# A change to a kernel

A Trainium2 kernel in Tile. Each change is traced through the code before it is run; then its result is given, and at the end why.

## The inputs

From the reference program:

~~~python
D_MODEL = 1024
BATCH = 1
SEQ = 1024
DEPTH = 2
N_EVEN = (DEPTH + 1) // 2
N_ODD = DEPTH // 2
ALPHA = (2 * DEPTH) ** 0.25
BETA = (8 * DEPTH) ** -0.25
LN_EPS = 1e-5
SC_WIDTH = D_MODEL
SC_KERNEL = 3
SSM_INNER = D_MODEL
SSM_HEADDIM = 64
SSM_HEADS = SSM_INNER // SSM_HEADDIM
SSM_GROUPS = 2
SSM_STATE = 128
SSM_CONV = 4
SSM_CHUNK = 128
SSM_XBC = SSM_INNER + 2 * SSM_GROUPS * SSM_STATE
MIX0_IN = 3 * SC_WIDTH + SSM_INNER + SSM_XBC + SSM_HEADS
MIX0_OUT = SC_WIDTH + SSM_INNER
FOX_HEADS = 16
FOX_HEADDIM = D_MODEL // FOX_HEADS
FOX_WIDTH = FOX_HEADS * FOX_HEADDIM
FOX_IN = 3 * FOX_WIDTH + FOX_HEADS
FOX_BLOCK = 128
D_FF = 2816
FFN_KERNEL = 3
kernel_name = 'hybrid_sconv_ssd_fox_deepnorm'
~~~

The reference program's inputs, by name, type and shape:

~~~text
x: float32 [1, 1024, 1024]
sc_ssm_w_in: float32 [1, 1024, 5648]
sc_conv_w: float32 [1, 3, 1024]
ssm_conv_w: float32 [1, 4, 1536]
ssm_conv_b: float32 [1, 1536]
ssm_dt_bias: float32 [1, 16]
ssm_a_log: float32 [1, 16]
ssm_d: float32 [1, 16]
ssm_norm_g: float32 [1, 1024]
sc_ssm_w_out: float32 [1, 2048, 1024]
fox_w_in: float32 [1, 1024, 3088]
fox_b_f: float32 [1, 16]
fox_w_out: float32 [1, 1024, 1024]
ffn_w_up: float32 [2, 1024, 5632]
ffn_conv_w: float32 [2, 3, 5632]
ffn_conv_b: float32 [2, 5632]
ffn_w_down: float32 [2, 2816, 1024]
ln_mix_g: float32 [2, 1024]
ln_mix_b: float32 [2, 1024]
ln_ffn_g: float32 [2, 1024]
ln_ffn_b: float32 [2, 1024]
~~~

## The kernel

This version passes the check below. Parts that the changes do not touch are left out, as marked.

~~~python
import math
from contextlib import ExitStack
from itertools import chain
import concourse.bass as bass
import concourse.tile as tile
from concourse import mybir
from concourse._compat import with_exitstack
from concourse.masks import make_identity
F32 = mybir.dt.float32
F32R = mybir.dt.float32r
BF16 = mybir.dt.bfloat16
AF = mybir.ActivationFunctionType
ALU = mybir.AluOpType
PSUM = bass.MemoryType.PSUM
DRAM = bass.MemoryType.DRAM
P = 128
L = 1024
D = 1024
NT = L // P
KD = D // P
NH = 16
DFF = 2816
NFF = DFF // P
ALPHA = 4.0 ** 0.25
EPS = 1e-5
MASKED = 1e38
LAG, VLAG = 2, 4
XLAG = 2
LEAD = 12
FILL, FILL7 = 36, 72
class Ring:
    def __init__(self, places):
        self.places, self.n = list(places), -1
    def __call__(self):
        self.n += 1
        return self.places[self.n % len(self.places)]
class Net:
    def __init__(self, ctx, tc, io):
        self.ctx, self.tc, self.nc, self.io = ctx, tc, tc.nc, io
        pool = lambda name, **k: ctx.enter_context(tc.tile_pool(name=name, **k))
        self.const = pool("const", bufs=1)
        self.xp = pool("xT", bufs=1)
        self.wp = pool("w", bufs=1)
        self.ps = pool("ps", bufs=1, space=PSUM)
        self.mm_next, self.after, self.late = 0, [], []
        self.low_engine = self.nc.vector
        self.dr = pool("dr", bufs=1, space=DRAM)
        self.small = pool("small", bufs=4)
        self.consts()
    def mm_ps(self):
        n, self.mm_next = self.mm_next, (self.mm_next + 1) % 3
        return self.ps.tile([P, L], F32, tag=f"mm{n}", name="mm")
    def sm_ps(self):
        return self.ps.tile([P, 512], F32, tag="sm", name="sm", bufs=2)
    def consts(self):
        nc, c, io = self.nc, self.const, self.io
        self.ident = c.tile([P, P], F32, name="ident")
        make_identity(nc, self.ident)
        self.tri = c.tile([P, P], F32, name="tri")
        nc.gpsimd.memset(self.tri, 1.0)
        nc.gpsimd.affine_select(out=self.tri, in_=self.tri, compare_op=ALU.is_ge, fill=0.0,
                                base=0, pattern=[[1, P]], channel_multiplier=-1)
        self.ones = c.tile([P, P], F32, name="ones")
        nc.gpsimd.memset(self.ones, 1.0)
        self.nhalf = c.tile([P, 16], F32, name="nhalf")
        nc.gpsimd.memset(self.nhalf, -0.5)
    def params(self):
        nc, c, io = self.nc, self.const, self.io
        def load(name, shape, src):
            t = c.tile(shape, F32, name=name)
            nc.sync.dma_start(t, src)
            return t
        self.ffn_cw = load("ffn_cw", [P, 2, 44, 3], io["ffn_conv_w"])
        self.ffn_cb = load("ffn_cb", [P, 2, 44], io["ffn_conv_b"])
        self.sc_cw = load("sc_cw", [P, 8, 3], io["sc_conv_w"])
        self.ssm_cw = load("ssm_cw", [P, 12, 4], io["ssm_conv_w"])
# ... lines 77 to 82 left out
        self.b_f = load("b_f", [P, NH], row(io["fox_b_f"]))
    def split(self, high, low, src, engine=None):
        self.nc.scalar.copy(high, src)
        (engine or self.nc.vector).tensor_sub(low, src, high.bitcast(F32))
    def raw(self, src):
        t = self.wp.tile([P, D], F32, tag="wraw", name="wraw", bufs=2)
        self.nc.sync.dma_start(t, src)
        return t
    def weight(self, src, into=None):
        h, l = into or [self.wp.tile([P, D], F32R, tag=t, name=t, bufs=2) for t in ("wh", "wl")]
        self.split(h, l, self.raw(src), self.low_engine)
        return h, l
    def pair(self, pool, tag, bufs):
        return [pool.tile([P, D], F32R, tag=tag + x, name=tag + x, bufs=bufs) for x in "hl"]
    def new_xT(self):
        self.xh = self.xp.tile([P, KD, L], F32R, tag="xh", name="xh")
        self.xl = self.xp.tile([P, KD, L], F32R, tag="xl", name="xl")
        self.fresh = 2
    def project(self, *srcs):
        nc = self.nc
        ws = [src if isinstance(src, (tuple, list)) else self.weight(src) for src in srcs]
        ps = [self.mm_ps() for _ in srcs]
        steps = [(half, k, t, n) for k in range(KD) for t in range(len(srcs)) for n in range(3) for half in range(2)]
        if self.fresh > 0:
            self.fresh -= len(srcs)
            steps.sort(key=lambda s: s[0])
        for half, k, t, n in steps:
            if half:
                while self.after:
                    self.after.pop(0)()
            h, l = ws[t]
            w, x = ((h, self.xh), (h, self.xl), (l, self.xh))[n]
            hs = slice(half * 512, half * 512 + 512)
            nc.tensor.matmul(ps[t][:, hs], lhsT=w[:, k * P:(k + 1) * P], rhs=x[:, k, hs],
                             start=(k == 0 and n == 0), stop=(k == KD - 1 and n == 2))
        return ps if len(srcs) > 1 else ps[0]
    def conv(self, out, ps, w, bias=None):
        nc = self.nc
        K = w.shape[-1]
        if bias is None:
            nc.scalar.activation(out, ps, AF.Copy, scale=w[:, K - 1:K])
        else:
            nc.scalar.activation(out, ps, AF.Identity, scale=w[:, K - 1:K], bias=bias)
        for s in range(1, K):
            nc.vector.scalar_tensor_tensor(out=out[:, s:], in0=ps[:, :L - s], scalar=w[:, K - 1 - s:K - s],
                                           in1=out[:, s:], op0=ALU.mult, op1=ALU.add)
    def big(self, pool, n, name, dtype=F32):
        return pool.tile([P, 2, L], dtype, tag=f"{pool.name}{n}", name=name)
    def two(self, *a):
        t = self.big(*a)
        return [t[:, 0, :], t[:, 1, :]]
    def new_combinations(self):
        flat = [self.xp.tile([P, KD, L], F32R, tag=t, name=t).rearrange("p k l -> p (k l)") for t in ("xh", "xl")]
        at = [f[:, n * 2048:(n + 1) * 2048] for f in flat for n in range(4)]
        at += [self.big(self.xe, n, "xc", F32R).rearrange("p k l -> p (k l)") for n in range(6)]
        at = [a.rearrange("p (k l) -> p k l", k=4) for a in at]
        self.xc = [(at[2 * m], at[2 * m + 1]) for m in range(7)]
    def to_xc(self, m, i, half):
        ps = self.sm_ps()
        for k in range(4):
            self.nc.tensor.transpose(ps[:, k * P:(k + 1) * P], half[:, k * P:(k + 1) * P], self.ident)
        ts = slice(i % 4 * P, i % 4 * P + P)
        h, l = self.xc[m]
        self.split(h[:, :, ts], l[:, :, ts], ps.rearrange("p (k t) -> p k t", k=4))
    def combine(self, i, r):
        V = self.nc.vector
        a, b = r[i], r[i + 4]
        lo, hi = slice(0, 512), slice(512, D)
        self.to_xc(2, i, b[:, hi])
        V.tensor_sub(a[:, lo], b[:, lo], a[:, lo])
        self.to_xc(3, i, a[:, lo])
        V.tensor_sub(b[:, lo], b[:, hi], b[:, lo])
        V.tensor_sub(a[:, hi], a[:, hi], b[:, hi])
        V.tensor_sub(b[:, hi], b[:, hi], a[:, lo])
        self.to_xc(4, i, b[:, hi])
        V.tensor_add(a[:, hi], a[:, hi], a[:, lo])
        self.late += [(5, i, b[:, lo]), (6, i, a[:, hi])]
    def late_combinations(self):
        while self.late:
            self.to_xc(*self.late.pop(0))
    def pair_a(self, a, ops):
        h, l = ops(), ops()
        self.split(h, l, a)
        return {n: (h[:, s], l[:, s]) for n, s in (("a11", slice(0, 512)), ("a12", slice(512, D)))}
    def pair_b(self, w, a, b, ops, sums):
        G = self.nc.gpsimd
        lo, hi = slice(0, 512), slice(512, D)
        s12, s34 = sums(), sums()
        G.tensor_tensor(s12[:, lo], b[:, lo], b[:, hi], op=ALU.add)
        G.tensor_tensor(s12[:, hi], s12[:, lo], a[:, lo], op=ALU.subtract)
        G.tensor_tensor(s34[:, lo], a[:, lo], b[:, lo], op=ALU.subtract)
        G.tensor_tensor(s34[:, hi], a[:, hi], s12[:, hi], op=ALU.subtract)
        def split(names, s):
            h, l = ops(), ops()
            self.split(h, l, s)
            w.update((n, (h[:, c], l[:, c])) for n, c in zip(names, (lo, hi)))
        split(("s1", "s2"), s12)
        bb = ops()
        self.split(bb[:, lo], bb[:, hi], b[:, hi])
        w["a22"] = bb[:, lo], bb[:, hi]
        yield
        split(("s3", "s4"), s34)
    def multiply(self, bank, w, m, more=False):
        x = self.xc[m]
        steps = [(k, n) for k in range(4) for n in range(3)]
        for k, n in steps:
            a, b = ((0, 0), (0, 1), (1, 0))[n]
            self.nc.tensor.matmul(bank, lhsT=w[a][:, k * P:(k + 1) * P], rhs=x[b][:, k, :],
                                  start=not more and (k, n) == steps[0], stop=(k, n) == steps[-1],
                                  skip_group_check=True)
    def pair_begin(self, w, c):
        xy = self.mm_ps()
        x, y = xy[:, :512], xy[:, 512:]
        self.multiply(x, w["a11"], 0)
        self.multiply(y, w["a12"], 1)
        self.nc.scalar.copy(c[:, 0, :], x)
        self.nc.vector.tensor_add(c[:, 0, :], c[:, 0, :], y)
        return x
    def pair_end(self, w, c, x, sixth_late):
# ... lines 202 to 204 left out
        def p5():
            self.multiply(z, w["s1"], 3)
            nc.scalar.copy(c[:, 3, :], z)
        def p7():
            self.multiply(v, w["s3"], 5)
            V.tensor_add(c[:, 3, :], c[:, 3, :], v)
        def p6():
            self.multiply(x, w["s2"], 4, more=True)
            nc.scalar.copy(c[:, 1:3, :], x.unsqueeze(1).broadcast_to([P, 2, 512]))
            V.tensor_add(c[:, 3, :], c[:, 3, :], x)
        def p3():
            self.multiply(z, w["s4"], 2, more=True)
# ... lines 217 to 219 left out
        V.tensor_add(c[:, 1:3, :], c[:, 1:3, :], zv.rearrange("p (a b) -> p a b", a=2))
    def down(self, ys, ws, evac, late=0, order=range(NT), lag=XLAG):
        nc = self.nc
        n = len(ys)
        blocks = [order[:3]] + [[i] for i in order[3:]] if late else [[i] for i in order]
        after = self.after
        for block in blocks:
            ps = {i: self.mm_ps() for i in block}
            for js in (range(n - late), range(n - late, n)):
                for i in block:
                    for j in js:
                        (yh, yl), (wh, wl) = ys[j], ws[j]
                        for m, (y, w) in enumerate(((yh, wh), (yh, wl), (yl, wh))):
                            for hs in (slice(0, 512), slice(512, D)):
                                nc.tensor.matmul(ps[i][:, hs], lhsT=y[:, i * P:(i + 1) * P], rhs=w[:, hs],
                                                 start=(j == 0 and m == 0), stop=(j == n - 1 and m == 2))
            while len(after) > lag - 1:
                after.pop(0)()
            after += [then for then in [evac(i, ps[i]) for i in block] if then]
# ... lines 239 to 252 left out
    def inv_sqrt(self, out, var, n):
        v = self.small.tile([P, n], F32, tag="isq", name="isq")
        self.nc.vector.tensor_scalar_add(v, var, EPS)
        self.nc.gpsimd.tensor_tensor(out, v, self.nhalf[:, :n], op=ALU.pow)
    def thin_weight(self, src, into):
        nc = self.nc
        raw = self.wp.tile([P, KD, P], F32, tag="wraw", name="wraw", bufs=2)
        nc.gpsimd.memset(raw, 0.0)
        nc.sync.dma_start(raw[:, :, :NH], src)
        self.split(*into, raw.rearrange("p k c -> p (k c)"))
        return into
    def token_major_16(self, ps, t):
        nc = self.nc
        nc.scalar.copy(t[:NH], ps[:NH])
        tp = self.sm_ps()
        for i in range(NT):
            nc.tensor.transpose(tp[:, i * NH:(i + 1) * NH], t[:NH, i * P:(i + 1) * P], self.ident[:NH, :NH])
        return tp
    def ln_params(self, pool, g, b, tag=None):
        t = [pool.tile([P, D], F32, name=n, **(dict(tag=tag, bufs=2) if tag else {})) for n in ("lng", "lnb")]
        for x, src in zip(t, (g, b)):
            self.nc.sync.dma_start(x, src.broadcast_to([P, D]))
        return t
    def layer_norm(self, r, ps, rsum, lg, lb, spare=None):
        nc, V = self.nc, self.nc.vector
        t = lambda name: self.small.tile([P, 1], F32, tag=name, name=name)
        nm, sq, rs = t("nm"), t("sq"), t("rs")
        V.tensor_scalar_mul(nm, rsum, -1.0 / D)
        squares, y = (ps, r) if spare is None else (spare, ps)
        nc.scalar.activation(squares, r, AF.Square, bias=nm, accum_out=sq)
        V.scalar_tensor_tensor(out=y, in0=r, scalar=nm, in1=lg, op0=ALU.add, op1=ALU.mult)
        V.tensor_scalar(sq, sq, 1.0 / D, EPS, op0=ALU.mult, op1=ALU.add)
        nc.gpsimd.tensor_tensor(rs, sq, self.nhalf[:, :1], op=ALU.pow)
        V.scalar_tensor_tensor(out=r, in0=y, scalar=rs, in1=lb, op0=ALU.mult, op1=ALU.add)
    def to_xT(self, i, r):
        nc = self.nc
        ts = slice(i * P, (i + 1) * P)
        for q in range(2):
            ps = self.sm_ps()
            for k in range(4):
                nc.tensor.transpose(ps[:, k * P:(k + 1) * P], r[:, (4 * q + k) * P:(4 * q + k + 1) * P], self.ident)
            ks = slice(4 * q, 4 * q + 4)
            self.split(self.xh[:, ks, ts], self.xl[:, ks, ts], ps.rearrange("p (k t) -> p k t", k=4))
    def ffn(self, layer, r, last):
        nc, tc, io = self.nc, self.tc, self.io
        xh, xl = self.xh, self.xl
        with tc.tile_pool(name=f"ffn{layer}", bufs=1) as fp:
            lg, lb = self.ln_params(fp, io["ln_ffn_g"][layer], io["ln_ffn_b"][layer])
            rsum = self.small.tile([P, NT], F32, tag="rsum", name="rsum", bufs=1)
            def up(j):
                t, begun = [], []
                if j == 0:
                    begun = self.project(*[io["ffn_w_up"][layer, c] for c in (j, NFF + j)])
                for c in (j, NFF + j):
                    ps = begun.pop(0) if begun else self.project(io["ffn_w_up"][layer, c])
                    a = fp.tile([P, L], F32, tag="ug", name="ug", bufs=4)
                    self.conv(a, ps, self.ffn_cw[:, layer, c], self.ffn_cb[:, layer, c:c + 1])
                    t.append(a)
                u, g = t
                nc.scalar.activation(g, g, AF.Silu)
                nc.vector.tensor_mul(u, u, g)
                h, l = self.pair(fp, "y", 4)
                self.split(h, l, u)
                return h, l
            spare = fp.tile([P, D], BF16, name="spare")
            ys = []
            groups = [range(g, g + 2) for g in range(0, NFF - 4, 2)] + [range(NFF - 4, NFF)]
            for group in groups:
                first, final = group[0] == 0, group[-1] == NFF - 1
                while len(ys) < min(group[-1] + 2, NFF):
                    ys.append(up(len(ys)))
                ws = []
                for n, j in enumerate(group):
                    into = self.pair(fp, "w", 3) if n < 3 else \
                        [fp.tile([P, D], F32R, tag="ug", name="w" + x, bufs=4) for x in "hl"]
                    ws.append(self.weight(io["ffn_w_down"][layer, j], into))
                if final and not last:
                    self.new_xT()
                def evac(i, ps):
                    nc.vector.scalar_tensor_tensor(out=r[i], in0=r[i], scalar=ALPHA if first else 1.0, in1=ps,
                                                   op0=ALU.mult, op1=ALU.add,
                                                   **({"accum_out": rsum[:, i:i + 1]} if final else {}))
                    if final:
                        self.layer_norm(r[i], ps, rsum[:, i:i + 1], lg, lb, spare if i > 4 else None)
                        if last:
                            nc.sync.dma_start(io["out"][i * P:(i + 1) * P, :], r[i])
                        else:
                            return lambda: self.to_xT(i, r[i])
                self.down([ys[j] for j in group], ws, evac, late=1 if final else 0)
    def ffn_pairs(self, layer):
        nc, tc, io = self.nc, self.tc, self.io
        V = nc.vector
        y_d = self.dr.tile([NFF, P, L], F32, name="y_d")
        ops = Ring(self.two(self.eb, 3, "wo", F32R))
        second = Ring([self.wp.tile([P, L], F32R, tag="wl", name="wo", bufs=2) for _ in range(2)])
        sums = Ring(self.two(self.eb, 2, "ws"))
        cs = Ring([self.big(self.eb, n, "c").rearrange("p k l -> p (k l)").rearrange("p (a b) -> p a b", a=4)
                   for n in range(2)])
        wide = {t: [self.wp.tile([P, L], F32, tag=t, name=n, bufs=2) for n in ns]
                for t, ns in (("wraw", ("wr", "wr")), ("wh", ("wr", "ug")), ("wl", ("ug", "ug")))}
        raws = Ring(wide["wraw"] + wide["wh"][:1])
        ug = Ring(wide["wh"][1:] + wide["wl"])
        def raw(c, t=None):
            t = raws() if t is None else t
            nc.sync.dma_start(t, io["ffn_w_up"][layer, c])
            return t
        def gate(j, c):
            flat = c.rearrange("p a b -> p (a b)")
            u, g = ug(), ug()
            for a, n, s in ((u, j, slice(0, L)), (g, NFF + j, slice(L, 2 * L))):
                self.conv(a, flat[:, s], self.ffn_cw[:, layer, n], self.ffn_cb[:, layer, n:n + 1])
            nc.scalar.activation(g, g, AF.Silu)
            V.tensor_mul(u, u, g)
            nc.sync.dma_start(y_d[j], u)
        a = [raw(0), raw(1)]
        w = [self.pair_a(t, o) for t, o in zip(a, (ops, second))]
        c = [cs(), cs()]
        third, last_of_half, fourth = self.after
        last_of_half()
        x = [self.pair_begin(w[0], c[0])]
        third()
        self.late_combinations()
        fourth()
        self.after.clear()
        self.late_combinations()
        ops.places += [self.rp.tile([P, L], F32R, tag=f"r{i}", name="wo") for i in (0, 4, 1, 5, 2, 6, 3, 7)]
        for _ in self.pair_b(w[0], a[0], raw(NFF), ops, sums):
            pass
        x.append(self.pair_begin(w[1], c[1]))
        then = self.pair_b(w[1], a[1], raw(NFF + 1), ops, sums)
        next(then)
        for j in range(NFF):
            if 2 <= j + 1 < NFF:
                a, b = raw(j + 1), raw(NFF + j + 1)
                w.append(self.pair_a(a, ops))
                then = self.pair_b(w[j + 1], a, b, ops, sums)
                next(then)
            self.pair_end(w[j], c[j], x[j], j == 0)
            next(then, None)
            if 2 <= j + 1 < NFF:
                c.append(cs())
                x.append(self.pair_begin(w[j + 1], c[j + 1]))
            gate(j, c[j])
        *staged, last = [self.wp.tile([P, D], F32, tag=t, name="raw", bufs=2) for t in ("wraw", "wraw", "wh", "wh")]
        staged = Ring(staged)
        rsum = self.small.tile([P, NT], F32, tag="rsum", name="rsum", bufs=1)
        spare = self.spare
        of = lambda pool, n: self.two(pool, n, "yw", F32R)
        fours = lambda a: [a[n:n + 4] for n in range(0, len(a), 4)]
        side = lambda: fours([t for n in range(6) for t in of(self.xe, n)] + of(self.eb, 0) + of(self.eb, 1))
        corner = lambda: [of(self.eb, 2) + of(self.eb, 3)]
        def centre(*tags):
            t = [self.xp.tile([P, KD, L], F32R, tag=t, name="yw" + t) for t in tags]
            return fours([a[:, k, :] for a in t for k in range(KD)])
        groups = [lambda: centre("xh", "xl"), side, lambda: centre("xh") + corner(), side,
                  lambda: centre("xl") + corner(), side]
        done = 0
        for n, places in enumerate(groups):
            begins, final = n == 0, n == len(groups) - 1
            ys, ws = [], []
            for place in places():
                for into, src in ((ys, y_d[done]), (ws, io["ffn_w_down"][layer, done])):
                    raw = staged()
                    nc.sync.dma_start(raw, src)
                    h, l = place[2 * (into is ws):][:2]
                    self.split(h, l, raw)
                    into.append((h, l))
                done += 1
            if begins:
                staged.places.append(last)
                r = [self.rp.tile([P, D], F32, tag=f"r{i}", name=f"r{i}") for i in range(NT)]
                for i in range(NT):
                    nc.sync.dma_start(r[i], self.x_d[i * P:(i + 1) * P, :])
            if final:
                lg, lb = self.two(self.eb, 2, "ln")
                nc.sync.dma_start(lg, io["ln_ffn_g"][layer].broadcast_to([P, D]))
                nc.sync.dma_start(lb, io["ln_ffn_b"][layer].broadcast_to([P, D]))
                self.new_xT()
            def evac(i, ps):
                V.scalar_tensor_tensor(out=r[i], in0=r[i], scalar=ALPHA if begins else 1.0, in1=ps,
                                       op0=ALU.mult, op1=ALU.add,
                                       **({"accum_out": rsum[:, i:i + 1]} if final else {}))
                if final:
                    self.layer_norm(r[i], ps, rsum[:, i:i + 1], lg, lb, spare if i > 4 else None)
                    return lambda: self.to_xT(i, r[i])
            self.down(ys, ws, evac, late=2 if begins else 1 if final else 0)
        assert done == NFF
        return r
    def mixer0(self):
        nc, tc, io = self.nc, self.tc, self.io
        V = nc.vector
        win = io["sc_ssm_w_in"]
        self.new_xT()
        self.fresh = 0
        first = []
        for k in range(KD):
            if k < 2:
                first.append(self.weight(win[32 + k]))
            raw = self.rp.tile([P, L], F32, tag=f"r{k}", name="xraw")
            nc.sync.dma_start(raw, io["xT"][k])
            self.split(self.xh[:, k, :], self.xl[:, k, :], raw)
        ya_d = self.dr.tile([8, P, L], F32, name="ya_d")
        acs_d = self.dr.tile([P, P], F32, name="acs_d")
        u_d = self.dr.tile([8, P, L], F32, name="u_d")
        self.x_d = self.dr.tile([L, D], F32, name="x_d")
        halves = lambda t: [t[:, :512], t[:, 512:]]
        cv = Ring(self.two(self.eb, 0, "cv"))
        if True:
            xs = [self.rp.tile([P, D], F32, tag=f"r{c}", name=f"xs{c}") for c in range(NT)]
            if True:
                rest = self.two(self.xe, 1, "Rx")
                rx, xdts = rest[:1], Ring(halves(rest[1]))
                bcs = self.two(self.xe, 2, "bc") + self.two(self.xe, 3, "bc")
                btoks = self.two(self.xe, 4, "btok")
                rest = self.two(self.xe, 5, "xy")
                xdds, yos = Ring(halves(rest[0])), Ring(halves(rest[1]))
                rest = self.two(self.eb, 2, "S")
                Ss = [Ring(halves(t)) for t in rest]
                rest = self.two(self.eb, 3, "sm")
# ... lines 472 to 486 left out
                ea = self.small.tile([P, NH], F32, tag="ea", name="ea", bufs=1)
# ... lines 488 to 533 left out
                def ssd(c, g):
# ... lines 535 to 540 left out
                    R = Rs()
# ... lines 542 to 570 left out
                    if c < NT - 1:
                        S = Ss[g]()
# ... lines 573 to 591 left out
            rstd = self.const.tile([P, 16], F32, name="rstd")
            def inv_rms(g, total):
                qps = self.sm_ps()
                for i in range(NT):
                    nc.tensor.matmul(qps[:, i:i + 1], lhsT=total[:, i * P:(i + 1) * P], rhs=self.ones[:, 0:1],
                                     start=True, stop=True)
                ms = self.small.tile([P, NT], F32, tag="ms", name="ms", bufs=1)
                V.tensor_scalar_mul(ms, qps[:, :NT], 1.0 / 512)
                self.inv_sqrt(rstd[:, g * NT:(g + 1) * NT], ms, NT)
# ... lines 601 to 619 left out
            r = [self.rp.tile([P, D], F32, tag=f"r{i}", name=f"r{i}") for i in range(NT)]
# ... lines 621 to 623 left out
            weights = lambda: [self.wp.tile([P, D], F32R, tag=t, name="yw", bufs=2) for t in ("wh", "wl")]
            rsum = self.small.tile([P, NT], F32, tag="rsum", name="rsum", bufs=1)
            x_d = self.x_d
            self.spare = self.eb.tile([P, D], BF16, tag="spare", name="spare")
            def operands(chunks, places, stage=self.raw):
                ys, ws = [], []
                for j, (y, w) in zip(chunks, places, strict=True):
                    h, l = y
                    raw = stage(ya_d[j] if j < 8 else u_d[j - 8])
                    if j < 8:
                        self.split(h, l, raw)
                    else:
                        gcol = self.norm_g[:, j - 8:j - 7]
                        nc.scalar.activation(h, raw, AF.Copy, scale=gcol)
                        V.scalar_tensor_tensor(out=l, in0=raw, scalar=gcol, in1=h.bitcast(F32),
                                               op0=ALU.mult, op1=ALU.subtract)
                    ys.append((h, l))
                    h, l = w
                    self.split(h, l, stage(io["sc_ssm_w_out"][j]))
                    ws.append((h, l))
                return ys, ws
            def evac(i, ps):
                if g == 0:
                    V.scalar_tensor_tensor(out=r[i], in0=r[i], scalar=ALPHA, in1=ps, op0=ALU.mult, op1=ALU.add)
                elif g < 3:
                    k = (g - 1) * NT + i
                    V.scalar_tensor_tensor(out=r[i], in0=ps, scalar=rstd[:, k:k + 1], in1=r[i],
                                           op0=ALU.mult, op1=ALU.add)
                else:
                    V.scalar_tensor_tensor(out=r[i], in0=r[i], scalar=1.0, in1=ps, op0=ALU.mult, op1=ALU.add,
                                           accum_out=rsum[:, i:i + 1])
                    self.layer_norm(r[i], ps, rsum[:, i:i + 1], lg, lb, self.spare if i in (3, 6, 7) else None)
                    nc.sync.dma_start(x_d[i * P:(i + 1) * P, :], r[i])
                    def then():
                        if i < 4:
                            self.to_xc(0, i, r[i][:, :512])
                            self.to_xc(1, i, r[i][:, 512:])
                        else:
                            self.combine(i - 4, r)
                    return then
            g = 0
            X, E = [lambda n, pool=pool: of(pool, n) for pool in (self.xe, self.eb)]
            places = [(X(0), X(1)), (X(2), X(3)), (X(4), X(5))]
            self.down(*operands(range(3), places), evac)
            inv_rms(1, total)
            g = 1
            centre = [self.xp.tile([P, KD, L], F32R, tag=t, name="yw" + t) for t in ("xh", "xl")]
            places = [([t[:, k, :] for t in centre], [t[:, k + 4, :] for t in centre]) for k in range(4)]
            self.down(*operands(range(8, 12), places), evac)
            g = 2
            places = [(X(0), X(1)), (X(2), X(3)), (X(4), X(5)), (E(0), E(1))]
            self.down(*operands(range(12, 16), places), evac)
            g = 3
            lg, lb = self.two(self.eb, 1, "ln")
            nc.sync.dma_start(lg, io["ln_mix_g"][0].broadcast_to([P, D]))
            nc.sync.dma_start(lb, io["ln_mix_b"][0].broadcast_to([P, D]))
            centre = [self.xp.tile([P, KD, L], F32, tag=t, name="raw" + t) for t in ("xh", "xl")]
            staged = Ring([t[:, k, :] for k in range(5) for t in centre])
            def stage(src):
                t = staged()
                nc.sync.dma_start(t, src)
                return t
            raws = [self.wp.tile([P, D], F32R, tag="wraw", name="yw", bufs=2) for _ in range(2)]
            places = [(E(3), raws), (E(2), weights()), (X(2), X(3)), (X(4), X(5)), (E(0), weights())]
            final = operands(range(3, 8), places, stage)
            self.new_combinations()
            self.down(*final, evac, late=3, order=[0, 4, 1, 5, 2, 6, 3, 7], lag=XLAG + 1)
        return r
    def attention(self, r_in):
        nc, tc, io = self.nc, self.tc, self.io
        V = nc.vector
        win = io["fox_w_in"]
        x_d = self.x_d
        o_d = self.o_d = self.dr.tile([8, P, L], F32, name="o_d")
        cum_d = self.dr.tile([NH, NT, P], F32, name="cum_d")
        for i in range(NT):
            nc.sync.dma_start(x_d[i * P:(i + 1) * P, :], r_in[i])
        with tc.tile_pool(name="fox", bufs=1) as fp:
            scratch = [t[:, n * P:(n + 1) * P] for t in
                       [self.rp.tile([P, L], F32, tag=f"r{k}", name="scratch") for k in (6, 7)] for n in range(5)]
            tmp = scratch.pop
            mask = tmp()
            nc.gpsimd.memset(mask, 0.0)
            nc.gpsimd.affine_select(out=mask, in_=mask, compare_op=ALU.is_ge, fill=MASKED,
                                    base=0, pattern=[[-1, P]], channel_multiplier=1)
            maskr = fp.tile([P, P], BF16, name="maskr")
            V.tensor_copy(maskr, mask)
            identr = fp.tile([P, P], BF16, name="identr")
            V.tensor_copy(identr, self.ident)
            fps = self.token_major_16(self.project(self.thin_weight(io["fox_w_f"], [self.wp.tile([P, D], F32R, tag=t, name=t, bufs=2) for t in ("wh", "wl")])), self.rp.tile([P, L], F32, tag="r5", name="t16"))
            fl = tmp()
            chead = lambda a: a.rearrange("p (c h) -> p c h", h=NH)
            V.tensor_add(chead(fl), chead(fps[:, :P]), self.b_f.unsqueeze(1).broadcast_to([P, NT, NH]))
            lp = self.log1p_exp_neg_abs(fl, [tmp() for _ in range(4)])
            V.tensor_scalar_min(fl, fl, 0.0)
# ... lines 719 to 740 left out
            def evacuations(pr, kind, n, ps):
                h = half[n]
                if n == 0:
                    if kind == "v":
                        tiles[pr, "v"] = fp.tile([P, NT, 2, P], F32R, tag="v", name="v", bufs=2)
                    elif kind == "k":
                        tiles[pr, "kl"] = [fp.tile([P, L], F32R, tag="kl", name="kl", bufs=3) for _ in range(2)]
                        tiles[pr, "kh"] = [fp.tile([P, L], F32R, tag="kh", name="kh", bufs=3) for _ in range(2)]
                    else:
                        tiles[pr, "q"] = [fp.tile([P, L], F32R, tag="q", name="q", bufs=3) for _ in range(2)]
                if kind == "v":
                    vc, v = fp.tile([P, 512], F32, tag="vc", name="vc", bufs=1), tiles[pr, "v"]
# ... lines 753 to 802 left out
            def rotating(name, slots):
                n = ring[name] = ring.get(name, -1) + 1
                pool, tag = slots[n % len(slots)]
                return pool.tile([P, L], F32, tag=tag, name=name)
            bias, probs, out = {}, {}, {}
            def scores(pr, e, i):
# ... lines 809 to 822 left out
                mn = self.small.tile([P, 1], F32, tag="mn", name="mn")
                V.tensor_tensor_reduce(out=s[:, :n], in0=wide[:, :n], in1=cb[:, :n], op0=ALU.add, op1=ALU.min,
                                       scale=1.0, scalar=3e38, accum_out=mn)
                sm = self.small.tile([P, 1], F32, tag="sum", name="sum", bufs=8)
# ... lines 827 to 830 left out
            def weigh(pr, e, i):
                g = i // 2
                if i % 2 == 0:
                    out[pr, e, g] = [self.rp.tile([P, 4, 256], F32R, tag=f"r{n}", name="p") if g % 2 == 0 else
                                     fp.tile([P, 4, 256], F32R, tag="p", name="p", bufs=4)
# ... lines 836 to 846 left out
            def values(pr, e, g):
                v = tiles[pr, "v"]
                pt = out.pop((pr, e, g))
                if (e, g) == (0, 0):
                    out[pr] = self.rp.tile([P, L], F32, tag="r6", name="o")
# ... lines 852 to 858 left out
                ot = fp.tile([64, 256], F32, tag="vc", name="ot", bufs=1)
# ... lines 860 to 868 left out
            def output_projection():
                yh, yl = [self.xp.tile([P, KD, L], F32R, tag=t, name="y" + t) for t in ("xh", "xl")]
# ... lines 871 to 877 left out
                for i in range(NT):
# ... lines 879 to 891 left out
                    if i in rests:
                        j = rests[i]
                        y, w = lefts[j] = places_of(j)
                        for into, src in ((y, o_d[j]), (w, io["fox_w_out"][j])):
                            raw = self.rp.tile([P, L], F32, tag="r7", name="late")
# ... lines 897 to 900 left out
            def places_of(j):
                own = lambda tag, bufs: fp.tile([P, L], F32R, tag=tag, name="late", bufs=bufs)
                weights = lambda: [self.wp.tile([P, D], F32R, tag=t, name="late", bufs=2) for t in ("wh", "wl")]
                if j == 4:
                    t = [own("q", 3), own("kh", 3)] + weights()
                elif j == 5:
                    v = fp.tile([P, 2, L], F32R, tag="v", name="late", bufs=2)
# ... lines 908 to 915 left out
            owed = 0
            def fill(until=None):
                nonlocal owed
                while (owed >= 1) if until is None else not until <= done:
                    next(steps, None)
                    owed -= 1
            for n in range(len(items) + VLAG):
                tasks, share = [], 0
                if n < len(items):
                    pr, e, i = items[n]
                    fill({(pr, kind, h) for kind in "kq" for h in range(1 + i // 4)})
                    if n == 0:
                        owed = LEAD
                    share = (FILL if pr < 7 else FILL7) * (i + 1) / 72
                    tasks.append(scores(pr, e, i))
                if 0 <= n - LAG < len(items):
                    tasks.append(weigh(*items[n - LAG]))
                if n >= VLAG and items[n - VLAG][2] % 2:
                    pr, e, i = items[n - VLAG]
                    fill({(pr, "v", h) for h in range(1 + i // 4)})
                    tasks.append(values(pr, e, i // 2))
                for task in tasks:
                    for part in task:
                        fill()
                        owed += share * part / len(tasks)
            for _ in steps:
                pass
            self.weight(io["fox_w_out"][7], lefts[7][1])
            ys, ws = zip(*(lefts[j] for j in range(4, 8)))
            r = [self.rp.tile([P, D], F32, tag=f"r{i}", name=f"r{i}") for i in range(NT)]
            for i in range(NT):
                nc.sync.dma_start(r[i], x_d[i * P:(i + 1) * P, :])
            lg, lb = [fp.tile([P, D], F32, tag=t, name=t) for t in ("s2", "cb1")]
            nc.sync.dma_start(lg, io["ln_mix_g"][1].broadcast_to([P, D]))
            nc.sync.dma_start(lb, io["ln_mix_b"][1].broadcast_to([P, D]))
            rsum = self.small.tile([P, NT], F32, tag="rsum", name="rsum", bufs=1)
            self.new_xT()
            def evac(i, ps):
                V.scalar_tensor_tensor(out=r[i], in0=r[i], scalar=1.0, in1=ps, op0=ALU.mult, op1=ALU.add,
                                       accum_out=rsum[:, i:i + 1])
                self.layer_norm(r[i], ps, rsum[:, i:i + 1], lg, lb)
                return lambda: self.to_xT(i, r[i])
            self.down(ys, ws, evac, late=1)
        return r
    def run(self):
        self.rp = self.ctx.enter_context(self.tc.tile_pool(name="r", bufs=1))
        with self.tc.tile_pool(name="xe", bufs=1) as self.xe, self.tc.tile_pool(name="eb", bufs=1) as self.eb:
            self.mixer0()
            r = self.ffn_pairs(0)
        r = self.attention(r)
        self.ffn(1, r, True)
@with_exitstack
def trunk(ctx, tc, io):
    Net(ctx, tc, io).run()
def _inputs(a):
    import numpy as np
    c = np.ascontiguousarray
    cols = lambda w: c(w.reshape(8, P, -1, P).transpose(2, 1, 0, 3).reshape(-1, P, D))
    rows = lambda w: c(w.reshape(-1, P, w.shape[-1]))
    by_ch = lambda w: c(w.reshape(-1, w.shape[-1] // P, P).transpose(2, 1, 0))
    thin = lambda w: c(w.reshape(8, P, NH).transpose(1, 0, 2))
    x = a["x"][0]
    w0, w1 = a["sc_ssm_w_in"][0], a["fox_w_in"][0]
# ... lines 979 to 1004 left out
def build(arrays):
    import concourse.bacc as bacc
    nc = bacc.Bacc("TRN2", target_bir_lowering=False, num_devices=1)
    io = {n: nc.dram_tensor(f"in_{n}", a.shape, mybir.dt.from_np(a.dtype), kind="ExternalInput").ap()
          for n, a in arrays.items()}
    io["out"] = nc.dram_tensor("out", (L, D), F32, kind="ExternalOutput").ap()
    with tile.TileContext(nc) as tc:
        trunk(tc, io)
    return nc
def kernel(**inputs):
    import numpy as np
    from concourse.bass_utils import run_bass_kernel_spmd
    arrays = _inputs({n: np.asarray(a) for n, a in inputs.items()})
    nc = build(arrays)
    r = run_bass_kernel_spmd(nc, [{f"in_{n}": a for n, a in arrays.items()}], core_ids=[0])
    return r.results[0]["out"].reshape(1, L, D)
~~~

## The check

Each version is built for the chip and then run in the instruction-level simulator with its race detector on. The run must end, and the outputs must be finite and agree with the reference within bounds. A version can fail by a data race, a semaphore race, a deadlock, NaN or inf, wrong values, a read of memory that it has not written, or a refusal by the build. The simulator fills memory that was never written with NaN and refuses most reads of bytes that still belong to an earlier tile. Tile gives a tile its slot at its first write; tiles of one tag take their slots in the order in which the code first writes them, while other ready work may be reordered; a deadlock over slots is found when the kernel is built.

## Change 1, to the kernel above

~~~diff
--- before.py
+++ after.py
@@ -42,7 +42,7 @@
         self.xp = pool("xT", bufs=1)
         self.wp = pool("w", bufs=1)
         self.ps = pool("ps", bufs=1, space=PSUM)
-        self.mm_next, self.after, self.late = 0, [], []
+        self.mm_next, self.after, self.late, self.xc = 0, [], [], []
         self.low_engine = self.nc.vector
         self.dr = pool("dr", bufs=1, space=DRAM)
         self.small = pool("small", bufs=4)
@@ -132,11 +132,14 @@
         t = self.big(*a)
         return [t[:, 0, :], t[:, 1, :]]
     def new_combinations(self):
+        self.xc = []
         flat = [self.xp.tile([P, KD, L], F32R, tag=t, name=t).rearrange("p k l -> p (k l)") for t in ("xh", "xl")]
-        at = [f[:, n * 2048:(n + 1) * 2048] for f in flat for n in range(4)]
-        at += [self.big(self.xe, n, "xc", F32R).rearrange("p k l -> p (k l)") for n in range(6)]
-        at = [a.rearrange("p (k l) -> p k l", k=4) for a in at]
-        self.xc = [(at[2 * m], at[2 * m + 1]) for m in range(7)]
+        self.add_combinations([f[:, n * 2048:(n + 1) * 2048] for f in flat for n in range(4)])
+    def side_combinations(self):
+        self.add_combinations([self.big(self.xe, n, "xc", F32R).rearrange("p k l -> p (k l)") for n in range(6)])
+    def add_combinations(self, places):
+        at = [a.rearrange("p (k l) -> p k l", k=4) for a in places]
+        self.xc += zip(at[::2], at[1::2])
     def to_xc(self, m, i, half):
         ps = self.sm_ps()
         for k in range(4):
@@ -154,9 +157,18 @@
         V.tensor_sub(b[:, lo], b[:, hi], b[:, lo])
         V.tensor_sub(a[:, hi], a[:, hi], b[:, hi])
         V.tensor_sub(b[:, hi], b[:, hi], a[:, lo])
-        self.to_xc(4, i, b[:, hi])
+        if len(self.xc) > 4:
+            self.to_xc(4, i, b[:, hi])
+        else:
+            self.late.append((4, i, b[:, hi]))
         V.tensor_add(a[:, hi], a[:, hi], a[:, lo])
         self.late += [(5, i, b[:, lo]), (6, i, a[:, hi])]
+    def combinations_of(self, i, r):
+        if i < 4:
+            self.to_xc(0, i, r[i][:, :512])
+            self.to_xc(1, i, r[i][:, 512:])
+        else:
+            self.combine(i - 4, r)
     def late_combinations(self):
         while self.late:
             self.to_xc(*self.late.pop(0))
@@ -293,56 +305,13 @@
                 nc.tensor.transpose(ps[:, k * P:(k + 1) * P], r[:, (4 * q + k) * P:(4 * q + k + 1) * P], self.ident)
             ks = slice(4 * q, 4 * q + 4)
             self.split(self.xh[:, ks, ts], self.xl[:, ks, ts], ps.rearrange("p (k t) -> p k t", k=4))
-    def ffn(self, layer, r, last):
-        nc, tc, io = self.nc, self.tc, self.io
-        xh, xl = self.xh, self.xl
-        with tc.tile_pool(name=f"ffn{layer}", bufs=1) as fp:
-            lg, lb = self.ln_params(fp, io["ln_ffn_g"][layer], io["ln_ffn_b"][layer])
-            rsum = self.small.tile([P, NT], F32, tag="rsum", name="rsum", bufs=1)
-            def up(j):
-                t, begun = [], []
-                if j == 0:
-                    begun = self.project(*[io["ffn_w_up"][layer, c] for c in (j, NFF + j)])
-                for c in (j, NFF + j):
-                    ps = begun.pop(0) if begun else self.project(io["ffn_w_up"][layer, c])
-                    a = fp.tile([P, L], F32, tag="ug", name="ug", bufs=4)
-                    self.conv(a, ps, self.ffn_cw[:, layer, c], self.ffn_cb[:, layer, c:c + 1])
-                    t.append(a)
-                u, g = t
-                nc.scalar.activation(g, g, AF.Silu)
-                nc.vector.tensor_mul(u, u, g)
-                h, l = self.pair(fp, "y", 4)
-                self.split(h, l, u)
-                return h, l
-            spare = fp.tile([P, D], BF16, name="spare")
-            ys = []
-            groups = [range(g, g + 2) for g in range(0, NFF - 4, 2)] + [range(NFF - 4, NFF)]
-            for group in groups:
-                first, final = group[0] == 0, group[-1] == NFF - 1
-                while len(ys) < min(group[-1] + 2, NFF):
-                    ys.append(up(len(ys)))
-                ws = []
-                for n, j in enumerate(group):
-                    into = self.pair(fp, "w", 3) if n < 3 else \
-                        [fp.tile([P, D], F32R, tag="ug", name="w" + x, bufs=4) for x in "hl"]
-                    ws.append(self.weight(io["ffn_w_down"][layer, j], into))
-                if final and not last:
-                    self.new_xT()
-                def evac(i, ps):
-                    nc.vector.scalar_tensor_tensor(out=r[i], in0=r[i], scalar=ALPHA if first else 1.0, in1=ps,
-                                                   op0=ALU.mult, op1=ALU.add,
-                                                   **({"accum_out": rsum[:, i:i + 1]} if final else {}))
-                    if final:
-                        self.layer_norm(r[i], ps, rsum[:, i:i + 1], lg, lb, spare if i > 4 else None)
-                        if last:
-                            nc.sync.dma_start(io["out"][i * P:(i + 1) * P, :], r[i])
-                        else:
-                            return lambda: self.to_xT(i, r[i])
-                self.down([ys[j] for j in group], ws, evac, late=1 if final else 0)
-    def ffn_pairs(self, layer):
+    def ffn_pairs(self, layer, last):
         nc, tc, io = self.nc, self.tc, self.io
         V = nc.vector
         y_d = self.dr.tile([NFF, P, L], F32, name="y_d")
+        if len(self.xc) == 4:
+            self.side_combinations()
+            self.spare = self.eb.tile([P, D], BF16, tag="spare", name="spare")
         ops = Ring(self.two(self.eb, 3, "wo", F32R))
         second = Ring([self.wp.tile([P, L], F32R, tag="wl", name="wo", bufs=2) for _ in range(2)])
         sums = Ring(self.two(self.eb, 2, "ws"))
@@ -393,7 +362,7 @@
                 c.append(cs())
                 x.append(self.pair_begin(w[j + 1], c[j + 1]))
             gate(j, c[j])
-        *staged, last = [self.wp.tile([P, D], F32, tag=t, name="raw", bufs=2) for t in ("wraw", "wraw", "wh", "wh")]
+        *staged, extra = [self.wp.tile([P, D], F32, tag=t, name="raw", bufs=2) for t in ("wraw", "wraw", "wh", "wh")]
         staged = Ring(staged)
         rsum = self.small.tile([P, NT], F32, tag="rsum", name="rsum", bufs=1)
         spare = self.spare
@@ -419,7 +388,7 @@
                     into.append((h, l))
                 done += 1
             if begins:
-                staged.places.append(last)
+                staged.places.append(extra)
                 r = [self.rp.tile([P, D], F32, tag=f"r{i}", name=f"r{i}") for i in range(NT)]
                 for i in range(NT):
                     nc.sync.dma_start(r[i], self.x_d[i * P:(i + 1) * P, :])
@@ -427,14 +396,18 @@
                 lg, lb = self.two(self.eb, 2, "ln")
                 nc.sync.dma_start(lg, io["ln_ffn_g"][layer].broadcast_to([P, D]))
                 nc.sync.dma_start(lb, io["ln_ffn_b"][layer].broadcast_to([P, D]))
-                self.new_xT()
+                if not last:
+                    self.new_xT()
             def evac(i, ps):
                 V.scalar_tensor_tensor(out=r[i], in0=r[i], scalar=ALPHA if begins else 1.0, in1=ps,
                                        op0=ALU.mult, op1=ALU.add,
                                        **({"accum_out": rsum[:, i:i + 1]} if final else {}))
                 if final:
                     self.layer_norm(r[i], ps, rsum[:, i:i + 1], lg, lb, spare if i > 4 else None)
-                    return lambda: self.to_xT(i, r[i])
+                    if last:
+                        nc.sync.dma_start(io["out"][i * P:(i + 1) * P, :], r[i])
+                    else:
+                        return lambda: self.to_xT(i, r[i])
             self.down(ys, ws, evac, late=2 if begins else 1 if final else 0)
         assert done == NFF
         return r
@@ -654,13 +627,7 @@
                                            accum_out=rsum[:, i:i + 1])
                     self.layer_norm(r[i], ps, rsum[:, i:i + 1], lg, lb, self.spare if i in (3, 6, 7) else None)
                     nc.sync.dma_start(x_d[i * P:(i + 1) * P, :], r[i])
-                    def then():
-                        if i < 4:
-                            self.to_xc(0, i, r[i][:, :512])
-                            self.to_xc(1, i, r[i][:, 512:])
-                        else:
-                            self.combine(i - 4, r)
-                    return then
+                    return lambda: self.combinations_of(i, r)
             g = 0
             X, E = [lambda n, pool=pool: of(pool, n) for pool in (self.xe, self.eb)]
             places = [(X(0), X(1)), (X(2), X(3)), (X(4), X(5))]
@@ -687,6 +654,7 @@
             places = [(E(3), raws), (E(2), weights()), (X(2), X(3)), (X(4), X(5)), (E(0), weights())]
             final = operands(range(3, 8), places, stage)
             self.new_combinations()
+            self.side_combinations()
             self.down(*final, evac, late=3, order=[0, 4, 1, 5, 2, 6, 3, 7], lag=XLAG + 1)
         return r
     def attention(self, r_in):
@@ -949,21 +917,25 @@
             nc.sync.dma_start(lg, io["ln_mix_g"][1].broadcast_to([P, D]))
             nc.sync.dma_start(lb, io["ln_mix_b"][1].broadcast_to([P, D]))
             rsum = self.small.tile([P, NT], F32, tag="rsum", name="rsum", bufs=1)
-            self.new_xT()
+            self.new_combinations()
             def evac(i, ps):
                 V.scalar_tensor_tensor(out=r[i], in0=r[i], scalar=1.0, in1=ps, op0=ALU.mult, op1=ALU.add,
                                        accum_out=rsum[:, i:i + 1])
                 self.layer_norm(r[i], ps, rsum[:, i:i + 1], lg, lb)
-                return lambda: self.to_xT(i, r[i])
-            self.down(ys, ws, evac, late=1)
-        return r
+                nc.sync.dma_start(x_d[i * P:(i + 1) * P, :], r[i])
+                return lambda: self.combinations_of(i, r)
+            self.down(ys, ws, evac, late=1, order=[0, 4, 1, 5, 2, 6, 3, 7], lag=XLAG + 1)
     def run(self):
         self.rp = self.ctx.enter_context(self.tc.tile_pool(name="r", bufs=1))
-        with self.tc.tile_pool(name="xe", bufs=1) as self.xe, self.tc.tile_pool(name="eb", bufs=1) as self.eb:
+        pools = lambda n: (self.tc.tile_pool(name=f"xe{n}", bufs=1), self.tc.tile_pool(name=f"eb{n}", bufs=1))
+        xe, eb = pools(0)
+        with xe as self.xe, eb as self.eb:
             self.mixer0()
-            r = self.ffn_pairs(0)
-        r = self.attention(r)
-        self.ffn(1, r, True)
+            r = self.ffn_pairs(0, False)
+        self.attention(r)
+        xe, eb = pools(1)
+        with xe as self.xe, eb as self.eb:
+            self.ffn_pairs(1, True)
 @with_exitstack
 def trunk(ctx, tc, io):
     Net(ctx, tc, io).run()
~~~

### Trace

1. The hunks in order.
- `__init__`: adds `self.xc = []`.
- `new_combinations`: resets `xc` and adds four pairs in tags `xh`, `xl`. `side_combinations` adds three pairs from `xe` slots 0..5.
- `combine`: combination 4 is made at once or queued in `late`, by `len(self.xc)`. `combinations_of` holds the old `then` body.
- `ffn` is removed. `ffn_pairs` gains `last`, makes side pairs and `spare` when `len(self.xc) == 4`, renames a staging tile `extra`, and can store to `io["out"]`.
- mixer0: both combination calls now stand before the last `down`.
- attention: `new_combinations` replaces `new_xT`, each `r[i]` is stored to `x_d`, and order and lag change.
- `run`: pools `xe0`/`eb0`, later `xe1`/`eb1`, and `ffn_pairs` twice.

2. Shape of `xc`. `flat` has two views of 8192 columns, cut into 8 pieces of 2048, each viewed `[P, 4, 512]`. `zip(at[::2], at[1::2])` gives (0,1), (2,3), (4,5), (6,7): four pairs. The side call adds six pieces as three pairs. In mixer0 the length is 7 before `down`, with the same places as the old `range(7)`. There `combine` takes the `> 4` branch, so layer 0 is unchanged.

3. Does attention leave exactly three closures for `third, last_of_half, fourth = self.after`? Blocks are [0,4,1], [5], [2], [6], [3], [7], with lag 3. After the first block, `after` is [0,4,1]. Block 5 pops 0, giving [4,1,5]; block 2 pops 4; block 6 pops 1; block 3 pops 5; block 7 pops 2. What is left is [6,3,7]: combine(2), the last token tile of the half, and combine(3). The names match. No layer-0 `to_xT` closures are left over: `project` empties `after` at its first `half` step, and attention calls it for the thin weight.

4. What runs when only four pairs exist? Closures 4 and 5 run inside attention as combine(0) and combine(1). They write `xc[2]` and `xc[3]`, both present. Number 4 is queued with `b[:, hi]`, whose value was just computed. The only statement after it writes `a[:, hi]`, so the queued view keeps its value. Combinations 5 and 6 were already queued. No index reaches 4 before the side pairs exist.

5. Layer 1 entry: length 4, so `side_combinations()` runs before `third()`. Combine(2) and combine(3) then see length 7 and make combination 4 directly. The queued (4,0), (5,0), (6,0), (4,1), (5,1), (6,1) are drained by `late_combinations`, which is called after `third()` and again after `fourth()`. So `xc[4]`, `xc[5]` and `xc[6]` have all four token slices before `pair_b` and `pair_end` use them. `pair_begin(w[0])` needs `xc[0]`, `xc[1]` for i = 0..3: 0, 1, 2 ran in `down`, and 3 is `last_of_half()`, called just before.

6. Are the r tiles still intact when drained? `ops.places += [... tag=f"r{i}" ...]` comes after both drains. The new tiles take each r slot at their first write, after the traced transposes of the old tile. `rp` is opened in `run` and outlives the fox pool, so no queued view points into a closed pool. The `xc` tiles for 0..3 are in `xp`, also persistent.

7. Residual through `x_d`. In attention, `r[i]` is loaded from `x_d` rows before `down`. `evac` then adds, normalises, and stores to the same rows. Combine overwrites `r[i]` in place later, a write after the DMA's read. Tile's tracking orders it. The DMA page of the Trainium skill says only a completion semaphore orders a DMA reading what an earlier one wrote. Here the load in `begins` reads the `x_d` DRAM tile, an access Tile tracks, so that wait is generated. The value saved is the normalised one, which `ALPHA if begins` needs.

8. `y_d` is made twice in `dr` with one buffer. The second first-writes at `gate(0)` of layer 1, while the first was last read by the staging loads of layer 0, all traced before. There is no later reader of the old one.

9. Are layer-1 weights in the form the pair scheme expects? Removed `ffn` read `io["ffn_w_up"][layer, c]` for `c` in (j, NFF+j) as eight plain lhsT chunks. `pair_a` and `pair_b` form their operands from the same plain chunks on the chip, with lo and hi as the K halves. The same array indexed by `layer` serves both; `_inputs` is partly left out, but both readings are of one plain layout. Down weights, conv columns and norm rows are all indexed by `layer`.

10. Slots of `wp` in layer 1. `wl` is first-written by `second` (two tiles), then by the `ug` tiles. `second` is read only by `pair_begin(w[1])` and its splits, before gate(0) writes `ug`'s `wl` tile. `wraw`, `wh` follow attention's last tiles of these tags, whose readers are in the finished `down` or before it. `eb` 3 `ops` and `eb` 0,1 `cs` are fresh slots. `pair_end` is partly left out, but its text does not depend on the layer; the `mm` rotation may start elsewhere, over three equal tags.

11. Old `xh`/`xl` in attention: `new_xT` stood exactly where `new_combinations` now stands, with the same tags and shapes. `places_of` is partly left out. The first writes come in the third block's pops instead of the second's, hence no earlier against the unseen operands.

12. Space. `xe1` is 6 × 8 KiB and `eb1` is 4 × 8 + 2 KiB, 82 KiB. Phase 0 holds the same slots beside the same `const`, `xp`, `wp`, `small` and `r`, and attention adds no tag to these. Phase 1 needs no more than phase 0. Tags follow `pool.name`, so "xe10" in `xe1` cannot mix with anything in `xe0`, and the pools are not open together. Left-out lines of mixer0 could name a tag of these pools literally; the printed ones name only `spare`.

13. PSUM: `mm` takes 3 × 2 banks, `sm` 2, total 8. Attention's three-tile first block fits the three `mm` tags, and closures use `sm` only.

14. The last layer: `spare` is taken from `self.spare`, reassigned in `eb1`, so no stale tile of `eb0` is used. `squares` writes it before anything could read it. The final group skips `new_xT`; evac returns None and `if then` filters it. All eight row blocks are stored to `out`. `staged.places.append(extra)` keeps the old tile despite the `last` parameter. `attention` returning None is ignored by `run`.

15. `xe, eb = pools(n)` creates both managers before entering either, where they were formerly created one by one. Entry order stays xe, then eb, and exit is reversed, so the stacking is the same.

16. Weighing. No fault was found. The riskiest access is the queued `(4, i, b[:, hi])` view, read after the fox pool closed; it closes through `rp` outliving attention and the drain before `ops.places +=`. Remaining risk lies in unseen lines and in layer 1's numerics under the pair scheme, which already serves layer 0. The forecast is a pass.

Verdict before the run: it passes the check (chance of passing: 86 in 100).

### Result

The version passed the check. It also gave the right result on a Trainium2 chip.

## Why change 1 passed

A near version deadlocked:

~~~text
DeadlockException: Deadlock detected!
Tile ywxh_3875 (needed by I-3879, InstActivation from kernel.py::610) is waiting for a slot of tag 'xh' of pool 'xT' (bufs=1); all of that tag's slots are held by xh_93.
Tile wraw_3885 (needed by I-3886, InstDMACopy from kernel.py::89) is waiting for a slot of tag 'wraw' (without tag= or offset=, a tile's tag is its name) of pool 'w' (bufs=2); all of that tag's slots are held by wraw_3877, wraw_3881.
If the tiles on a line above must be live at the same time, raise bufs= for their tag or give some of them another tag.
  line 990, in kernel: nc = build(arrays)
  line 983, in build: with tile.TileContext(nc) as tc:
~~~

From that version to this one:

~~~diff
--- before.py
+++ after.py
@@ -133,4 +133,5 @@
         return [t[:, 0, :], t[:, 1, :]]
     def new_combinations(self):
+        self.xc = []
         flat = [self.xp.tile([P, KD, L], F32R, tag=t, name=t).rearrange("p k l -> p (k l)") for t in ("xh", "xl")]
         self.add_combinations([f[:, n * 2048:(n + 1) * 2048] for f in flat for n in range(4)])
@@ -157,9 +158,9 @@
         V.tensor_sub(a[:, hi], a[:, hi], b[:, hi])
         V.tensor_sub(b[:, hi], b[:, hi], a[:, lo])
-        V.tensor_add(a[:, hi], a[:, hi], a[:, lo])
         if len(self.xc) > 4:
             self.to_xc(4, i, b[:, hi])
         else:
             self.late.append((4, i, b[:, hi]))
+        V.tensor_add(a[:, hi], a[:, hi], a[:, lo])
         self.late += [(5, i, b[:, lo]), (6, i, a[:, hi])]
     def combinations_of(self, i, r):
@@ -362,5 +363,5 @@
                 x.append(self.pair_begin(w[j + 1], c[j + 1]))
             gate(j, c[j])
-        *staged, last = [self.wp.tile([P, D], F32, tag=t, name="raw", bufs=2) for t in ("wraw", "wraw", "wh", "wh")]
+        *staged, extra = [self.wp.tile([P, D], F32, tag=t, name="raw", bufs=2) for t in ("wraw", "wraw", "wh", "wh")]
         staged = Ring(staged)
         rsum = self.small.tile([P, NT], F32, tag="rsum", name="rsum", bufs=1)
@@ -388,5 +389,5 @@
                 done += 1
             if begins:
-                staged.places.append(last)
+                staged.places.append(extra)
                 r = [self.rp.tile([P, D], F32, tag=f"r{i}", name=f"r{i}") for i in range(NT)]
                 for i in range(NT):
@@ -410,5 +411,4 @@
             self.down(ys, ws, evac, late=2 if begins else 1 if final else 0)
         assert done == NFF
-        self.xc = []
         return r
     def mixer0(self):
~~~

`ffn_pairs` now takes a parameter `last`, read after the staging tiles are made: `if not last: self.new_xT()` and the choice in `evac`. The place easiest to break is the unpacking between. The near version wrote `*staged, last = [...]`, so the flag became a tile, likely truthy, in layer 0 too. `new_xT()` was then skipped, and `self.xh` stayed the tile made by `new_xT()` in `mixer0`. Attention's `project` reads `self.xh`, so that tile, likely `xh_93`, could not be released until attention. `mixer0` had already asked for the single slot of tag `xh` with its `centre` tiles named "yw" + t. The message says exactly that: `ywxh_3875`, needed by I-3879, an activation, waits on `xh_93`. The `wraw` line is likely the queue of staged loads behind it.

The passing version writes `*staged, extra` and `staged.places.append(extra)`. `last` keeps False in layer 0, `new_xT()` runs, and the old tile's readers end in `mixer0`. The other differences are likely inert: the empty `xc` moves from the end of `ffn_pairs` to the start of `new_combinations`, and the moved `tensor_add` writes only `a[:, hi]`, while combination 4 reads `b[:, hi]`. The rule of one slot per tag with `bufs=1` comes from the code and the message.

The trace in hindsight. The forecast was right. Step 14 touched the deciding place, "keeps the old tile despite the `last` parameter", but did not say that the old name would overwrite the flag and keep mixer0's `xh` alive.

Step 5 is false in one detail: it has `pair_b` use `xc[4]`, `xc[5]` and `xc[6]`. `pair_b` reads only weight tiles; `multiply`, called in `pair_end`, reads `xc`.

Step 11 is false for `xh`: "third block's pops instead of the second's". With lag 3, block [5] pops closure 0, which writes `xc[0]` and `xc[1]`, both in `xh`, so the first write of `xh` is in the second block in both versions. Only `xl`, which holds `xc[2]` and `xc[3]`, waits for closure 4 in the third block.

Step 12 is false: "attention adds no tag to these". It names `small`, yet `scores` puts `mn` and `sum` (bufs=8) there, and no printed line outside attention does.

Steps 9, 10, 11 and 12 leaned on lines left out. The pass settles the doubts on space, layer 1's numerics and `pair_end`; the correct chip run agrees.

To carry over. When a function gains a flag parameter, check every later assignment in its body for the same name before each read of the flag. If the flag guards a re-allocation such as `new_xT()`, check which old tile later readers would keep alive in a tag with one slot.
